# A change to a kernel

A Trainium2 kernel in raw Bass for eight cores. Each change is traced through the code before it is run; then its result is given, and at the end why.

## The inputs

From the reference program:

~~~python
D_MODEL = 1024
BATCH = 8
SEQ = 2048
DEPTH = 1
DEC_BATCH = 32
DEC_SEQ = 16
PAST_LEN = 1024
CHUNK = 64
HEAD_DIM = 64
N_Q_HEADS = (D_MODEL // 2) // HEAD_DIM
N_KV_HEADS = 2
GQA_GROUP = N_Q_HEADS // N_KV_HEADS
WINDOW = 128
WIN_CHUNKS = WINDOW // CHUNK
ATTN_WIDTH = N_Q_HEADS * HEAD_DIM
KV_WIDTH = N_KV_HEADS * HEAD_DIM
POOL_WINDOWS = (2, 4, 8, 16)
N_POOL_GROUPS = len(POOL_WINDOWS)
POOL_WIDTH = D_MODEL // 2
POOL_GROUP_WIDTH = POOL_WIDTH // N_POOL_GROUPS
POOL_PAD = max(POOL_WINDOWS) - 1
MIX_WIDTH = ATTN_WIDTH + POOL_WIDTH
IN_WIDTH = ATTN_WIDTH + 2 * KV_WIDTH + POOL_WIDTH
D_FF = ((8 * D_MODEL + 3 * 256 - 1) // (3 * 256)) * 256
PLE_DIM = 256
N_BUCKETS = 32
MAX_DISTANCE = 128
RMS_EPS = 1e-6
MASK_VALUE = -1e30
def setup_inputs(seed: int = 0) -> dict:
    key = jax.random.key(seed)
    ks = jax.random.split(key, 24)
    nrm = lambda k, shape, s=1.0: jax.random.normal(k, shape, jnp.float32) * s
    win_rows = min(WINDOW, PAST_LEN)
    return {
        "x_prompt": nrm(ks[0], (BATCH, SEQ, D_MODEL)),
        "x_sample": nrm(ks[1], (DEC_BATCH, DEC_SEQ, D_MODEL)),
        "cache_k": nrm(ks[2], (DEPTH, DEC_BATCH, win_rows, N_KV_HEADS, HEAD_DIM)),
        "cache_v": nrm(ks[3], (DEPTH, DEC_BATCH, win_rows, N_KV_HEADS, HEAD_DIM)),
        "state_pool": nrm(ks[4], (DEPTH, DEC_BATCH, POOL_PAD, POOL_WIDTH)),
        "p_prompt": nrm(ks[5], (DEPTH, BATCH, SEQ, PLE_DIM)),
        "p_sample": nrm(ks[6], (DEPTH, DEC_BATCH, DEC_SEQ, PLE_DIM)),
        "rel_bias_table": nrm(ks[7], (N_BUCKETS, N_Q_HEADS), 0.5),
        "g_mix_pre": 1.0 + nrm(ks[8], (DEPTH, D_MODEL), 0.05),
        "w_in": nrm(ks[9], (DEPTH, D_MODEL, IN_WIDTH), D_MODEL ** -0.5),
        "attn_sinks": nrm(ks[10], (DEPTH, N_Q_HEADS), 0.5),
        "w_pool": nrm(ks[11], (DEPTH, N_POOL_GROUPS, POOL_GROUP_WIDTH, POOL_GROUP_WIDTH), POOL_GROUP_WIDTH ** -0.5),
        "pool_scale": 1.0 + nrm(ks[12], (DEPTH, POOL_WIDTH), 0.05),
        "w_out": nrm(ks[13], (DEPTH, MIX_WIDTH, D_MODEL), MIX_WIDTH ** -0.5),
        "g_mix_post": 1.0 + nrm(ks[14], (DEPTH, D_MODEL), 0.05),
        "g_ffn_pre": 1.0 + nrm(ks[15], (DEPTH, D_MODEL), 0.05),
        "w_ffn_gate": nrm(ks[16], (DEPTH, D_MODEL, D_FF), D_MODEL ** -0.5),
        "w_ffn_up": nrm(ks[17], (DEPTH, D_MODEL, D_FF), D_MODEL ** -0.5),
        "w_ffn_down": nrm(ks[18], (DEPTH, D_FF, D_MODEL), D_FF ** -0.5),
        "g_ffn_post": 1.0 + nrm(ks[19], (DEPTH, D_MODEL), 0.05),
        "w_ple": nrm(ks[20], (DEPTH, PLE_DIM, D_MODEL), PLE_DIM ** -0.5),
        "w_ple_gate": nrm(ks[21], (DEPTH, D_MODEL, D_MODEL), D_MODEL ** -0.5),
    }
~~~

## The kernel

This version passes the check below. Parts that the changes do not touch are left out, as marked.

~~~python
import contextlib
import itertools
import math
import numpy as np
import concourse.bacc as bacc
import concourse.bass as bass
import concourse.mybir as mybir
from concourse.bass_utils import run_bass_kernel_spmd
F32 = mybir.dt.float32
BF16 = mybir.dt.bfloat16
AF = mybir.ActivationFunctionType
ALU = mybir.AluOpType
# ... lines 13 to 17 left out
DFF = 2816
NFC = DFF // 128
# ... lines 20 to 54 left out
class PsumCounts:
# ... lines 56 to 60 left out
        before = self.done[bank]
# ... lines 62 to 65 left out
    def bank(self, key):
        return self.place[key][0]
    def filled(self, key):
        return self.place[key][1]
def numbered(keys):
    return {k: n + 1 for n, k in enumerate(keys)}
def build_program():
    nc = bacc.Bacc("TRN2", target_bir_lowering=False)
    def din(name, shape):
        return nc.dram_tensor(name, list(shape), F32, kind="ExternalInput").ap()
    def dout(name, shape):
        return nc.dram_tensor(name, list(shape), F32, kind="ExternalOutput").ap()
# ... lines 78 to 107 left out
    gcol = {0: sb("gcol0", [128, 8], F32), 2: sb("gcol2", [128, 8], F32)}
    gb = sb("gb", [128, 1024], F32)
    hb_at = place["at"]
    hb = [sb("hb%d" % i, [128, 1024], BF16) for i in range(2)]
# ... lines 112 to 167 left out
    actT = sb("actT", [128, NFC, 384], BF16)
# ... lines 169 to 178 left out
    hT2 = nc.alloc_sbuf_tensor_at("hT2", [128, 8, 384], BF16, offset=tmp_at + 2048)
# ... lines 180 to 199 left out
    def rows_of(t):
        return 128 if t < 16 else NS
    def slot_of(t):
        return t // 2 if t < 16 else 7
    def slot_cols(t):
        a = (t % 2) * 128 if t < 16 else 256
        return a, a + rows_of(t)
# ... lines 207 to 211 left out
    GROUPS = ((0, 1, 2), (3, 4, 5), (6, 7, 8), (9, 10, 11), (12, 13), (14, 15, 16))
    GN = [sum(rows_of(t) for t in g) for g in GROUPS]
# ... lines 214 to 233 left out
    FP_BANK = {t: (0, 4)[j] if len(g) == 2 else (0, 2, 0)[j] if g[0] == 14 else (0, 2, 4)[j] for g in GROUPS for j, t in enumerate(g)}
# ... lines 235 to 240 left out
    def z_key(s, oc):
        return ("z", s, [z for z in ZG[s] if oc in z][0])
    def down_order(g):
        tiles, after = GROUPS[g], list(GROUPS[g + 1] if g < 5 else ())
        out = []
        for j, t in enumerate(tiles):
            now = after if j == len(tiles) - 1 else after[:1]
            out += [("norm", u) for u in now] + [("down", t)]
            after = after[len(now):]
        if g == 0:
            out = [("norm", 3), ("down", 0), ("down", 1), ("norm", 4), ("norm", 5), ("down", 2)]
        return out
    PT_AT = {g: {5 * j + 1 if g != 4 else 6 * j + 2: t for j, t in enumerate(GROUPS[g - 1])} for g in range(1, 6)}
    PR_AT = {g: {5 * j + 4 if g != 4 else 6 * j + 6: t for j, t in enumerate(GROUPS[g - 1])} for g in range(1, 6)}
    PT_AT[0], PR_AT[0] = {}, {}
    PT_AT[1], PR_AT[1] = {5 * t + 5: t for t in range(3)}, {5 * t + 8: t for t in range(3)}
    def stat(kind, n):
        base, ring_n, width = {"n1": (0, 4, 8), "mp": (32, 4, 8), "at": (64, 4, 16), "n2": (128, 4, 8), "fp": (160, 4, 8)}[kind]
# ... lines 259 to 264 stand in the diff
    rows_ring = itertools.cycle((6, 7))
    N_qk = numbered((s, oc, p) for s in range(8) for oc in ((4, 0, 1, 3) if s < 7 else (4, 0, 1, 2, 3)) for p in range(2 if s == 7 else 1))
    N_u = numbered((s, z[0], p) for s in range(8) for z in z_of(s, 5, 6, 7, 8) for p in range(2 if s == 7 else 1))
    PL = [((0, 1), (2, 3)) if s < 7 else ((0,), (1,), (2,), (3,)) for s in range(8)]
    N_pl = numbered((s, gs) for s in range(8) for gs in PL[s])
    N_exp = numbered((a, k) for a in range(NITEM) for k in range(4 if a < 32 else 1))
    WINDOWS = [[(s, 0)] if s < 7 else [(7, 0), (7, 1)] for s in range(8)]
    N_m = numbered((a, k) for a in range(NITEM) for k in range(4 if 2 <= a < 32 else 1))
    N_dt = numbered((w, gi) for s in range(8) for part in ((0, 1), (2, 3)) for w in WINDOWS[s] for gi in part)
    N_step = numbered((w, k) for s in range(8) for part in ((0, 1), (2, 3)) for w in WINDOWS[s] for k in part)
    def act_done(g, c):
        return NFC * g + c + 1
    with contextlib.ExitStack() as stack:
        def sem(name):
            return stack.enter_context(nc.semaphore(name))
        full = [sem("bank_full%d" % b) for b in range(8)]
        ld_identf = sem("ld_identf"); ld_invc = sem("ld_invc"); ld_gb = [sem("ld_gb%d" % i) for i in range(2)]; ld_gcol = [sem("ld_gcol%d" % i) for i in range(2)]
        ld_sink = sem("ld_sink"); ld_tab = sem("ld_tab"); ld_j2 = sem("ld_j2")
        st_rb = sem("st_rb"); ld_hk = sem("ld_hk")
        ld_wA = [sem("ld_wA%d" % i) for i in range(2)]
        ld_wpl = sem("ld_wpl"); ld_wo = sem("ld_wo"); ld_wpg = sem("ld_wpg"); ld_wpe = sem("ld_wpe")
        ld_wg = [sem("ld_wg%d" % i) for i in range(5)]
        ld_wu = [sem("ld_wu%d" % i) for i in range(5)]
        ld_wd = [sem("ld_wd%d" % i) for i in range(3)]
        ld_xn = [sem("ld_xn%d" % i) for i in range(3)]
        ld_xr = [sem("ld_xr%d" % i) for i in range(2)]
        st_x1 = [sem("st_x1%d" % i) for i in range(2)]
        ld_x1 = sem("ld_x1"); ld_x1g = sem("ld_x1g")
# ... lines 293 to 299 stand in the diff
        a_sq = {k: sem("a_sq_" + k) for k in KINDS}
        g_ep = {k: sem("g_ep_" + k) for k in KINDS}
        g_rs = {k: sem("g_rs_" + k) for k in KINDS}
        d_hT = {"n1": sem("d_h1"), "n2": sem("d_h2")}
        d_pn = sem("d_pn"); d_x1 = sem("d_x1"); g_hb = sem("g_hb"); d_hb = sem("d_hb"); a_hb = sem("a_hb")
        a_qk = sem("a_qk"); d_u = sem("d_u"); a_v = sem("a_v"); a_ck = sem("a_ck"); d_us = sem("d_us"); d_stg = sem("d_stg")
        g_step = sem("g_step"); d_fix = sem("d_fix"); d_dm = sem("d_dm"); d_dt = sem("d_dt"); d_uc = sem("d_uc"); a_pl = sem("a_pl")
        d_sk = sem("d_sk"); d_S = sem("d_S"); d_m = sem("d_m"); a_P = sem("a_P"); d_r = sem("d_r"); g_Pn = sem("g_Pn")
        d_pt0 = sem("d_pt0"); d_pt = sem("d_pt"); a_o = sem("a_o")
        a_sg = sem("a_sg"); d_sg = sem("d_sg"); d_act = sem("d_act"); d_fp = sem("d_fp"); d_x2 = sem("d_x2")
        a_x2b = sem("a_x2b"); a_x2T = sem("a_x2T"); d_pT = sem("d_pT"); a_sig = sem("a_sig"); d_t3 = sem("d_t3"); d_y = sem("d_y")
        def hb_done(n):
            return (d_hb, n + 1) if n < 4 else (a_hb, n - 3) if n < 20 else (g_hb, n - 19)
        block = stack.enter_context(nc.Block())
        def tensor(pe):
            def norm_transposes(kind, t, bank):
                n = t if kind == "n1" else 17 + t
                rows = rows_of(t)
                for s, v in P.take((kind, t), bank, (d_hT[kind], t + 1)):
                    pe.wait_ge(s, v)
                pe.wait_ge(*hb_done(n))
                for k in range(8):
                    m = pe.transpose(PSB[bank][:, k * 128:k * 128 + rows], hb[n % 2][0:rows, k * 128:(k + 1) * 128], ident[0:rows, 0:rows])
                m.then_inc(full[bank], 1)
            def proj(s, z):
                n = slot_len(s)
                bank = next(ring)
                last = 1 if s == 7 else 0
                done = (a_qk, N_qk[s, z[-1] if s == 7 or z != (1, 2) else 1, last]) if z[0] < 5 else (d_u, N_u[s, z[0], last])
                for sm, v in P.take(("z", s, z), bank, done):
                    pe.wait_ge(sm, v)
                pe.wait_ge(d_hT["n1"], 17 if s == 7 else 2 * s + 2)
                if s == 0:
                    pe.wait_ge(ld_wA[0 if z[0] < 5 else 1], 16)
# ... lines 334 to 337 left out
                m.then_inc(full[bank], 1)
            def v_rows(t):
# ... lines 340 to 354 left out
                m.then_inc(full[bank], 1)
            def last_rows(j):
                a, b_ = slot_cols(15 + j)
                for (pi, c1, c2) in ((0, 0, 512), (1, 512, 768)):
# ... lines 359 to 363 left out
                    m.then_inc(full[bank], 1)
            def pool_map(s):
# ... lines 366 to 369 left out
                for gs in PL[s]:
# ... lines 371 to 375 left out
                    m.then_inc(full[bank], 1)
            def scores(a):
# ... lines 378 to 384 left out
                if a < 32:
                    pe.wait_ge(a_qk, N_qk[a // 4, 3, 0])
                    for kv in range(2):
# ... lines 388 to 391 left out
                        m.then_inc(full[kv], 1)
                else:
# ... lines 394 to 399 left out
                    m.then_inc(full[0], 1)
            def p_transposes(a):
# ... lines 402 to 412 left out
                m.then_inc(full[2], 1)
            def p_times_v(a):
# ... lines 415 to 420 left out
                if a == 32:
                    pe.wait_ge(ld_vsc, 16)
                t = a // 2
                for kv in range(2):
                    if a < 32:
                        cols, vcols = slice(kv * 256, kv * 256 + 256), slice(kv * 64, kv * 64 + 128)
                        out = PF[2][:, 0:256]
                        if has_past(a):
                            pe.matmul(out, V[:, (t - 1) % 8, vcols], PnT0[:, cols], start=(kv == 0), stop=False)
                        m = pe.matmul(out, V[:, t % 8, vcols], PnT1[:, cols], start=(kv == 0 and not has_past(a)), stop=(kv == 1))
                    else:
                        cols, kvc = slice(kv * 64, kv * 64 + 64), slice(kv * 64, kv * 64 + 64)
                        pe.matmul(PF[2][kvc, 0:64], Vsc[:, a - 32, kvc], PnT0[:, cols], start=True, stop=False)
                        m = pe.matmul(PF[2][kvc, 0:64], Vsn[0:16, a - 32, kvc], PnT1[0:16, cols], start=False, stop=True)
                m.then_inc(full[2], 1)
            def sample_caches():
# ... lines 437 to 439 left out
                pe.wait_ge(ld_spx, 16)
# ... lines 441 to 443 left out
                m.then_inc(full[bank], 1)
# ... lines 445 to 447 left out
                pe.wait_ge(ld_ck, 16)
                for b in range(4):
                    m = pe.transpose(PSB[bank][:, b * 128:(b + 1) * 128], ckb[:, b, :], ident[:])
                m.then_inc(full[bank], 1)
            def w_out_rows(t):
# ... lines 453 to 458 left out
                for hf in range(2):
# ... lines 460 to 465 left out
                    m.then_inc(full[bank], 1)
            def gate_up(g, c):
# ... lines 468 to 474 left out
                if c == 0:
                    pe.wait_ge(d_hT["n2"], GROUPS[g][-1] + 1)
# ... lines 477 to 480 left out
                for k in range(8):
                    m = pe.matmul(PF[gbank][:, 0:n], wg[blk][:, k, cc:cc + 128], hT2[:, k, 0:n], start=(k == 0), stop=(k == 7))
                m.then_inc(full[gbank], 1)
# ... lines 484 to 487 left out
                for k in range(8):
                    m = pe.matmul(PF[ubank][:, 0:n], wu[blk][:, k, cc:cc + 128], hT2[:, k, 0:n], start=(k == 0), stop=(k == 7))
                m.then_inc(full[ubank], 1)
            def down(t, hf, c0=0, c1=NFC):
                g = [g for g in range(6) if t in GROUPS[g]][0]
                j = GROUPS[g].index(t)
                rows = rows_of(t)
# ... lines 495 to 498 left out
                for c in range(c0, c1):
                    if j == 0 and hf == 0:
                        pe.wait_ge(d_act, act_done(g, c))
                        if g == 0 and c in (0, 6, 14):
                            pe.wait_ge(ld_wd[(0, 6, 14).index(c)], 16)
                    m = pe.matmul(PF[bank + hf][0:rows, :], actT[:, c, j * 128:j * 128 + rows], wd(c)[:, hf * 512:(hf + 1) * 512],
                                  start=(c == 0), stop=(c == NFC - 1))
                if c1 == NFC:
                    m.then_inc(full[bank + hf], 1)
            def p_rows_transposes(t):
                rows = rows_of(t)
# ... lines 510 to 515 left out
                m.then_inc(full[bank], 1)
            def ple_transposes(t):
                rows = rows_of(t)
# ... lines 519 to 523 left out
                m.then_inc(full[4], 1)
                p_rows_transposes(t)
            def last_ple():
                rows = rows_of(16)
                for h in range(2):
# ... lines 529 to 533 left out
                    m.then_inc(full[2 + h], 1)
                for hf in range(2):
# ... lines 536 to 540 left out
                    m.then_inc(full[hf], 1)
                for h in range(2):
                    pe.wait_ge(a_x2T, 17 + h - DMA_T)
                    for hf in range(2):
# ... lines 545 to 549 left out
                        if h == 1:
                            m.then_inc(full[4 + hf], 1)
            def ple_rows(t):
                rows = rows_of(t)
                if t == 0:
                    pe.wait_ge(ld_wpg, 16); pe.wait_ge(ld_wpe, 16)
                for hf in range(2):
                    for s, v in P.take(("pe", t, hf), 6 + hf, (d_y, t + 1)):
                        pe.wait_ge(s, v)
                    if t < DMA_T:
                        pe.wait_ge(ld_pT[t % 2], 16 * (t // 2 + 1))
# ... lines 561 to 564 left out
                    m.then_inc(full[6 + hf], 1)
                if t < DMA_T:
                    pe.wait_ge(ld_x2T, 16 * (t + 1))
                else:
                    pe.wait_ge(a_x2T, t - DMA_T + 1)
                for hf in range(2):
# ... lines 571 to 574 left out
                    m.then_inc(full[4 + hf], 1)
# ... lines 576 to 579 left out
            pe.matmul(PF[bank][0:8, 0:256], tb32[0:32, :], oh[0:32, :], start=True, stop=True).then_inc(full[bank], 1)
            for j, i in enumerate((0, 2)):
                bank = next(ring)
                P.take(("gcol", i), bank, (d_gcol, j + 1))
                pe.wait_ge(ld_gcol[j], 16)
                pe.matmul(PF[bank][:, 0:8], gtmp2[j][0:8, :], identf[0:8, 0:8], start=True, stop=True).then_inc(full[bank], 1)
            pe.wait_ge(d_ident, 1)
            norm_transposes("n1", 0, next(ring))
            norm_transposes("n1", 1, next(ring))
# ... lines 589 to 591 left out
            for pi in (0, 2):
# ... lines 593 to 595 left out
                pe.matmul(PF[bank][:, 0:384], j2[:, 0, :], Hk[:, pi:pi + 2, :], start=True, stop=True).then_inc(full[bank], 1)
# ... lines 597 to 601 left out
            pe.matmul(PF[bank][:, 5:149], j2[:, 1, :], Hks[:], start=True, stop=True).then_inc(full[bank], 1)
            for n in range(STEPS):
# ... lines 604 to 608 left out
                if n == 0:
                    norm_transposes("n1", 2, next(ring))
                    norm_transposes("n1", 3, next(ring))
# ... lines 612 to 627 left out
                if n in TR1_AT:
                    norm_transposes("n1", TR1_AT[n], next(ring))
                if n in TR2_AT:
                    norm_transposes("n2", TR2_AT[n], next(ring))
# ... lines 632 to 639 left out
                        v_rows(2 * i + 2 + cc // 2)
                for c in GU_AT.get(n, ((), ()))[1]:
                    gate_up(0, c)
                if n == 27:
                    v_rows(16)
                if n in (28, 29):
                    last_rows(n - 28)
                if n in WO_AT and WO_AT[n] == 16:
                    w_out_rows(16)
            for g in range(6):
                for c in range(EARLY if g == 0 else 0, NFC):
                    gate_up(g, c)
                    if c in PT_AT[g] and PT_AT[g][c] >= DMA_T:
                        ple_transposes(PT_AT[g][c])
                    if c in PR_AT[g]:
                        ple_rows(PR_AT[g][c])
                for what, t in down_order(g):
# ... lines 657 to 663 stand in the diff
                        ple_rows(14)
                        down(16, 1)
                    elif t == 0:
                        for u in (0, 1):
                            for hf in range(2):
                                down(u, hf, 0, 14)
                        for hf in range(2):
                            down(0, hf, 14)
                    elif t == 1:
                        for hf in range(2):
                            down(1, hf, 14)
                    elif t == 2:
                        down(2, 1)
                    else:
                        down(t, 0)
                        down(t, 1)
            ple_transposes(15)
            p_rows_transposes(16)
            ple_rows(15)
            last_ple()
        block.tensor(tensor)
        def scalar(act):
            def full_of(key):
                act.wait_ge(full[P.bank(key)], P.filled(key))
            def row_squares(kind, t):
                rows = rows_of(t)
                n = t if kind == "n1" else 17 + t
                c = stat(kind, t)
                if kind == "n1":
                    src = xn[t % 3]
                    act.wait_ge(ld_xn[t % 3], 16 * (t // 3 + 1))
# ... lines 695 to 701 stand in the diff
            def norm_rows(kind, t):
                rows = rows_of(t)
                n = t if kind == "n1" else 17 + t
                c = stat(kind, t)
                src = xn[t % 3] if kind == "n1" else xn[0]
                act.wait_ge(g_rs[kind], t + 1)
                act.activation(out=hb[n % 2][0:rows, :], in_=src[0:rows, :], func=AF.Copy, scale=stats[0:rows, c + 4:c + 5]).then_inc(a_hb, 1)
            def mix_squares(t):
                rows = rows_of(t)
                c = stat("mp", t)
                if t == 0:
                    act.wait_ge(d_us, 1)
                for hf in range(2):
                    key = ("mp", t, hf)
                    full_of(key)
                    if t > 0:
                        act.wait_ge(a_sq["mp"], 2 * t + hf - 1)
# ... lines 719 to 784 left out
            def ffn_squares(t):
                rows = rows_of(t)
# ... lines 787 to 789 left out
                junk = x2b[:] if t < 14 else hT2[:].rearrange("p k t -> p (k t)")[:, 0:1024]
# ... lines 791 to 794 left out
            def last_squares(h):
# ... lines 796 to 798 left out
                junk = hT2[:].rearrange("p k t -> p (k t)")[:, 512 * h:512 * h + 512]
# ... lines 800 to 816 left out
            def ple_cast(t):
                rows = rows_of(t)
                act.wait_ge(d_x2, t + 1)
                if t > 0:
                    if t - 1 < DMA_T:
                        act.wait_ge(ld_x2T, 16 * t)
                    else:
                        full_of(("x2", t - 1))
                    act.wait_ge(d_t3, min(t, 14))
                if t < 14:
                    act.wait_ge(a_sq["fp"], [g[-1] + 1 for g in GROUPS if t in g][0])
                act.activation(out=x2b[0:rows, :], in_=xs2[t % 3][0:rows, :], func=AF.Copy).then_inc(a_x2b, 1)
            def ple_copy(t):
                rows = rows_of(t)
                full_of(("x2", t))
                if t > 0:
                    full_of(("pg", t - 1, 1))
                act.activation(out=x2T[:, :, 0:rows], in_=PSB[4].rearrange("p (k t) -> p k t", k=8)[:, :, 0:rows], func=AF.Copy).then_inc(a_x2T, 1)
            def ple_tanh(t):
# ... lines 836 to 842 stand in the diff
            act.dma_start(out=tb32[0:32, :], in_=table[:, :]).then_inc(ld_tab, 16)
            act.dma_start(out=oh[0:32, :], in_=c_onehot[:, :]).then_inc(ld_tab, 16)
            for j, gsrc in enumerate((g_mix_pre, g_ffn_pre)):
                act.dma_start(out=gtmp2[j][0:8, :], in_=bass.AP(tensor=gsrc.tensor, offset=0, ap=[[128, 8], [1, 128]])).then_inc(ld_gcol[j], 16)
            act.wait_ge(g_snk, 1)
            act.dma_start(out=snk[0:2, 0:4], in_=sinks_t[:, :]).then_inc(ld_sink, 16)
            act.dma_start(out=snk[2:10, 4:5], in_=bass.AP(tensor=sinks.tensor, offset=0, ap=[[1, 8], [1, 1]])).then_inc(ld_sink, 16)
            act.dma_start(out=sel[0:10, :], in_=c_sel[:, :]).then_inc(ld_sink, 16)
            act.dma_start(out=j2[:], in_=c_j2.rearrange("p (k q) -> p k q", k=2)).then_inc(ld_j2, 16)
            for t in range(2):
                row_squares("n1", t)
            act.wait_ge(d_rsb, 1)
            act.dma_start(out=rb_dram[:, :], in_=rsb[0:8, :]).then_inc(st_rb, 16)
            act.wait_ge(st_rb, 16)
            for hh in range(2):
                act.dma_start(out=Hk[hh * 64:(hh + 1) * 64, :, :], in_=bass.AP(tensor=rb_dram.tensor, offset=hh * 256, ap=[[1, 64], [512, 4], [1, 192]])).then_inc(ld_hk, 16)
            act.dma_start(out=Hks[:], in_=bass.AP(tensor=rb_dram.tensor, offset=48, ap=[[256, 8], [1, 16], [1, 144]])).then_inc(ld_hk, 16)
            for z in z_of(0, 4, 1, 3):
# ... lines 861 to 863 left out
            for n in range(STEPS):
# ... lines 865 to 887 left out
                if n in HB2_AT:
                    norm_rows("n2", HB2_AT[n])
# ... lines 890 to 897 left out
                if n in SQ2_AT:
                    row_squares("n2", SQ2_AT[n])
# ... lines 900 to 903 left out
            for g in range(6):
                after = GROUPS[g + 1] if g < 5 else ()
                next_at = (17,) if g == 0 else (15, 18)
                for c in range(EARLY if g == 0 else 0, NFC):
# ... lines 908 to 914 left out
                    if c in next_at and after:
                        row_squares("n2", after[next_at.index(c)])
                late = after[len(next_at):]
                for t in late[:1]:
                    row_squares("n2", t)
                for t in GROUPS[g]:
                    if t == 1:
                        row_squares("n2", late[1])
# ... lines 923 to 927 left out
                        last_squares(1)
                    else:
                        ffn_squares(t)
                    if t == 14:
                        ple_cast(14)
            ple_copy(15)
            last_cast(0)
            last_cast(1)
            ple_tanh(15)
            for h in range(2):
                last_copy(h)
            for h in range(2):
                last_tanh(h)
        block.scalar(scalar)
        def vector(dve):
            def full_of(key):
                dve.wait_ge(full[P.bank(key)], P.filled(key))
# ... lines 945 to 950 stand in the diff
                    s = slot_of(t)
                    dst = hT[s % 2]
                    if s >= 2:
                        full_of(z_key(s - 2, 8))
                else:
                    g = [g for g in range(6) if t in GROUPS[g]][0]
                    a = 128 * GROUPS[g].index(t)
                    b_ = a + rows
                    dst = hT2
                if kind == "n1" and t == 0:
                    dve.wait_ge(d_gcol, 2)
                dve.tensor_tensor(out=dst[:, :, a:b_], in0=PSB[P.bank(key)].rearrange("p (k t) -> p k t", k=8)[:, :, 0:rows],
                                  in1=gcol[0 if kind == "n1" else 2][:].unsqueeze(2).to_broadcast([128, 8, rows]), op=ALU.mult).then_inc(d_hT[kind], 1)
            def first_rows(t):
                dve.wait_ge(g_rs["n1"], t + 1)
                if t > 1:
                    full_of(("n1", t - 2))
                c = stat("n1", t)
                dve.tensor_scalar(out=hb[t % 2][:], in0=xn[t % 3][:], scalar1=stats[:, c + 4:c + 5], scalar2=None, op0=ALU.mult).then_inc(d_hb, 1)
            def mix_scale(t):
                rows = rows_of(t)
                if t == 0:
                    dve.wait_ge(ld_gb[0], 16)
                for hf in range(2):
                    mp = PF[P.bank(("mp", t, hf))][0:rows, :]
                    dve.wait_ge(a_sq["mp"], 2 * t + hf + 1)
                    dve.tensor_tensor(out=mp, in0=mp, in1=gb[0:rows, hf * 512:(hf + 1) * 512], op=ALU.mult).then_inc(d_pn, 1)
            def mix_residual(t):
                rows = rows_of(t)
# ... lines 980 to 982 left out
                for hf in range(2):
                    hs = slice(hf * 512, (hf + 1) * 512)
                    dve.wait_ge(d_pn, 2 * t + hf + 1)
                    dve.scalar_tensor_tensor(out=xr[t % 2][0:rows, hs], in0=PF[P.bank(("mp", t, hf))][0:rows, :], scalar=stats[0:rows, c + 4:c + 5],
                                             in1=xr[t % 2][0:rows, hs], op0=ALU.mult, op1=ALU.add).then_inc(d_x1, 1)
# ... lines 988 to 997 left out
            def window_diff(w, gi):
# ... lines 999 to 1001 left out
                if p == 1:
                    dve.scalar_tensor_tensor(out=dT[:, gi, 256:320].rearrange("p (b t) -> p b t", t=16), in0=win[:, 4 * gi:4 * gi + 4, 16:32],
                                             scalar=1.0 / POOL_W[gi], in1=uTs[:, 4 * gi:4 * gi + 4, 16:32],
                                             op0=ALU.mult, op1=ALU.subtract).then_inc(d_dt, 1)
                elif s > 0:
                    full_of(("pl", s - 1, PL[s - 1][-1]))
                    dve.scalar_tensor_tensor(out=dT[:, gi, 0:256], in0=win[:, gi, 16:272], scalar=1.0 / POOL_W[gi], in1=uT[:, gi, 16:272],
                                             op0=ALU.mult, op1=ALU.subtract).then_inc(d_dt, 1)
                else:
                    if gi == 0:
                        dve.wait_ge(ld_invc, 16)
                    dve.tensor_tensor(out=fixt[:, gi, :], in0=win[:, gi, 16:32], in1=invc[:, gi * 16:(gi + 1) * 16], op=ALU.mult).then_inc(d_fix, 1)
                    dve.scalar_tensor_tensor(out=dT[:, gi, 0:256], in0=win[:, gi, 16:272], scalar=1.0 / POOL_W[gi], in1=uT[:, gi, 16:272],
                                             op0=ALU.mult, op1=ALU.subtract).then_inc(d_dm, 1)
# ... lines 1016 to 1051 left out
            def state_rows(j):
                for (pi, c1, c2) in ((0, 0, 512), (1, 512, 768)):
                    key = ("stg", j, pi)
                    rows = rows_of(15 + j)
                    full_of(key)
                    dve.tensor_copy(out=xn[1 + j][0:rows, c1:c2], in_=PF[P.bank(key)][0:rows, 0:c2 - c1]).then_inc(d_stg, 1)
            def times_both(c):
# ... lines 1059 to 1061 left out
                dve.scalar_tensor_tensor(out=sg[:, 0:n], in0=sg[:, 0:n], scalar=1.0, in1=PF[P.bank(gk)][:, 0:n], op0=ALU.add, op1=ALU.mult).then_inc(d_sg, 1)
# ... lines 1063 to 1066 left out
                dve.scalar_tensor_tensor(out=actT[:, c, 0:n], in0=sg[:, 0:n], scalar=0.5, in1=PF[P.bank(uk)][:, 0:n], op0=ALU.mult, op1=ALU.mult).then_inc(d_act, 1)
            def times_up(g, c):
# ... lines 1069 to 1072 left out
                if c == 0 and g > 0:
                    full_of(("fp", GROUPS[g - 1][-1], 1))
                dve.tensor_tensor(out=actT[:, c, 0:n], in0=PF[P.bank(uk)][:, 0:n], in1=sg[:, 0:n], op=ALU.mult).then_inc(d_act, 1)
            def ffn_norm(t):
                rows = rows_of(t)
# ... lines 1078 to 1082 left out
                dve.scalar_tensor_tensor(out=pq[0:rows, :], in0=pq[0:rows, :], scalar=stats[0:rows, c + 4:c + 5], in1=gb[0:rows, :],
                                         op0=ALU.mult, op1=ALU.mult).then_inc(d_fp, 1)
# ... lines 1085 to 1087 left out
            def last_norm():
# ... lines 1089 to 1091 left out
                for h in range(2):
                    hs = slice(512 * h, 512 * h + 512)
                    pf = PF[P.bank(("fp", 16, h))][0:NS, :]
                    dve.scalar_tensor_tensor(out=pf, in0=pf, scalar=stats[0:NS, c + 4:c + 5], in1=gb[0:NS, hs], op0=ALU.mult, op1=ALU.mult).then_inc(d_fp, 1)
                    dve.wait_ge(d_fp, 17 + h)
                    dve.tensor_tensor(out=xs2[1][0:NS, hs], in0=pf, in1=xs2[1][0:NS, hs], op=ALU.add).then_inc(d_x2, 1)
            def last_add(h):
# ... lines 1099 to 1101 left out
                dve.scalar_tensor_tensor(out=PF[h][0:NS, :], in0=sig(16)[0:NS, hs], scalar=1.0, in1=PF[h][0:NS, :], op0=ALU.add, op1=ALU.mult).then_inc(d_t3, 1)
                dve.wait_ge(d_t3, 17 + h)
                dve.tensor_tensor(out=xs2[1][0:NS, hs], in0=PF[h][0:NS, :], in1=xs2[1][0:NS, hs], op=ALU.add).then_inc(d_y, 1)
            def ple_copy(t):
                rows = rows_of(t)
# ... lines 1107 to 1109 left out
                dve.tensor_scalar(out=pT[t % 2][:, :, 0:rows], in0=PSB[P.bank(("p", t))][:, 0:256].rearrange("p (k t) -> p k t", k=2)[:, :, 0:rows],
                                  scalar1=0.5, scalar2=None, op0=ALU.mult).then_inc(d_pT, 1)
            def ple_add(t):
                rows = rows_of(t)
                dve.wait_ge(a_sig, t + 1)
                full_of(("pe", t, 0)); full_of(("pe", t, 1))
                dve.scalar_tensor_tensor(out=PQ[3][0:rows, :], in0=sig(t)[0:rows, :], scalar=1.0, in1=PQ[3][0:rows, :],
                                         op0=ALU.add, op1=ALU.mult).then_inc(d_t3, 1)
                dve.wait_ge(d_t3, t + 1)
                dve.scalar_tensor_tensor(out=xs2[t % 3][0:rows, :], in0=PQ[3][0:rows, :], scalar=0.5 if t < DMA_T else 1.0, in1=xs2[t % 3][0:rows, :],
                                         op0=ALU.mult, op1=ALU.add).then_inc(d_y, 1)
# ... lines 1121 to 1126 left out
            for i in (0, 2):
                full_of(("gcol", i))
                dve.tensor_copy(out=gcol[i][:], in_=PF[P.bank(("gcol", i))][:, 0:8]).then_inc(d_gcol, 1)
# ... lines 1130 to 1138 left out
            dve.tensor_copy(out=bias[:, :, 0:1], in_=PF[P.bank(("sinks",))][:, 0:4].unsqueeze(2)).then_inc(d_bias, 1)
            dve.tensor_copy(out=bias_s[:], in_=PF[P.bank(("sinks",))][:, 4:149]).then_inc(d_bias, 1)
            dve.wait_ge(d_bias, 4)
            for n in range(STEPS):
# ... lines 1143 to 1161 left out
                if n in TR2_AT:
                    norm_cols("n2", TR2_AT[n])
# ... lines 1164 to 1166 left out
                if n == 3:
                    dve.wait_ge(ld_wpl, 32)
                    dve.tensor_tensor(out=wpl[:], in0=wplf[:], in1=psb[:], op=ALU.mult).then_inc(d_wpl, 1)
# ... lines 1170 to 1191 left out
            for g in range(6):
                for c in range(EARLY if g == 0 else 0, NFC):
# ... lines 1194 to 1198 left out
                for what, t in down_order(g):
                    if what == "norm":
                        norm_cols("n2", t)
# ... lines 1202 to 1214 left out
        def gpsimd(pool):
            def full_of(key):
                pool.wait_ge(full[P.bank(key)], P.filled(key))
            def rstd(kind, t):
                rows = rows_of(t)
                c = stat(kind, t)
                if kind == "mp" or (kind, t) == ("fp", 16):
                    pool.wait_ge(a_sq[kind], 2 * (t + 1) if kind == "mp" else 18)
                    pool.tensor_scalar(out=stats[0:rows, c + 2:c + 3], in0=stats[0:rows, c:c + 1], scalar1=stats[0:rows, c + 1:c + 2], scalar2=EPS,
                                       op0=ALU.add, op1=ALU.add).then_inc(g_ep[kind], 1)
                else:
                    pool.wait_ge(a_sq[kind], t + 1)
                    pool.tensor_scalar(out=stats[0:rows, c + 2:c + 3], in0=stats[0:rows, c:c + 1], scalar1=EPS, scalar2=None,
                                       op0=ALU.add).then_inc(g_ep[kind], 1)
                pool.wait_ge(g_ep[kind], t + 1)
                pool.tensor_tensor(out=stats[0:rows, c + 4:c + 5], in0=stats[0:rows, c + 2:c + 3], in1=stats[0:rows, HALF:HALF + 1],
                                   op=ALU.pow).then_inc(g_rs[kind], 1)
# ... lines 1232 to 1238 left out
            def window_sum(w, k):
# ... lines 1240 to 1244 left out
                if k == 0:
# ... lines 1246 to 1249 left out
                    elif s > 0:
# ... lines 1251 to 1254 left out
                                   op=ALU.add).then_inc(g_step, 1)
            def normalise(a):
                nk = keys_of(a)[1]
                c0 = stat("at", a)
                np_ = 4 if a < 32 else 1
                pool.wait_ge(d_r, a + 1)
                if a > 1:
                    full_of(("T", a - 2))
                if a == 0:
                    pool.wait_ge(d_clear, 3)
                k0 = first_col(a)
                pool.tensor_tensor(out=Pn[a % 2][:, 0:np_, k0:k0 + nk], in0=Sb[a % 2][:, 0:np_, 1:1 + nk],
                                   in1=stats[:, c0 + 8:c0 + 8 + np_].unsqueeze(2).to_broadcast([128, np_, nk]), op=ALU.mult).then_inc(g_Pn, 1)
            def norm_rows(kind, t):
                rows = rows_of(t)
                n = t if kind == "n1" else 17 + t
                c = stat(kind, t)
# ... lines 1272 to 1278 stand in the diff
            def x1_load(t):
                pool.wait_ge(*hb_done(16 + t))
                pool.wait_ge(st_x1[t % 2], 16 * (t // 2 + 1))
                pool.dma_start(out=xn[0][0:rows_of(t), :], in_=sc_x[t, 0:rows_of(t), :]).then_inc(ld_x1g, 16)
            def p_load(t):
                if t > 1 and t - 2 < DMA_T:
                    pool.wait_ge(ld_pT[t % 2], 16 * (t // 2))
                elif t > 1:
                    full_of(("p", t - 2))
                src = p_p[t * 128:(t + 1) * 128, :] if t < 16 else p_s[:, :]
                pool.dma_start(out=pbf[t % 2][0:rows_of(t), :], in_=src).then_inc(ld_p[t % 2], 16)
            pool.memset(snk[0:10, :], 0.0).then_inc(g_snk, 1)
            pool.memset(uT[:, :, 0:16], 0.0).then_inc(g_init, 1)
            pool.memset(stats[:, HALF:HALF + 1], -0.5).then_inc(g_half, 1)
            pool.dma_start(out=wA[:, :, 0:640], in_=w_in_v[:, :, 0:640]).then_inc(ld_wA[0], 16)
            pool.wait_ge(g_half, 1)
            for t in range(2):
# ... lines 1296 to 1301 left out
            pool.dma_start(out=ckb[:], in_=ck.rearrange("b k c -> k b c")).then_inc(ld_ck, 16)
            for n in range(STEPS):
# ... lines 1304 to 1312 left out
                if n in HB2_AT:
                    rstd("n2", HB2_AT[n])
                if n == 1:
                    pool.dma_start(out=wo[:], in_=w_out.rearrange("(k p) c -> p k c", p=128)).then_inc(ld_wo, 16)
                    pool.dma_start(out=Vsc[:], in_=cv.rearrange("b k c -> k b c")).then_inc(ld_vsc, 16)
# ... lines 1318 to 1338 left out
            for g in range(6):
                before = GROUPS[g - 1] if g > 0 else ()
                after = GROUPS[g + 1] if g < 5 else ()
                for t in before:
                    p_load(t + 2)
                for t in after:
                    norm_rows("n2", t)
# ... lines 1346 to 1353 left out
                for t in GROUPS[g]:
# ... lines 1355 to 1358 left out
        def sync(sp):
            def xn_load(t):
                if t >= 3:
                    sp.wait_ge(*hb_done(t - 3))
                src = x_p[t * 128:(t + 1) * 128, :] if t < 16 else x_s[:, :]
                sp.dma_start(out=xn[t % 3][0:rows_of(t), :], in_=src).then_inc(ld_xn[t % 3], 16)
            def xr_load(t):
# ... lines 1366 to 1368 left out
                sp.dma_start(out=xr[t % 2][0:rows_of(t), :], in_=src).then_inc(ld_xr[t % 2], 16)
            def x1_store(t):
                sp.wait_ge(d_x1, 2 * (t + 1))
                sp.dma_start(out=sc_x[t, 0:rows_of(t), :], in_=xr[t % 2][0:rows_of(t), :]).then_inc(st_x1[t % 2], 16)
            def x1_load(t):
                sp.wait_ge(*hb_done(16 + t if t > 0 else 15))
                sp.wait_ge(st_x1[t % 2], 16 * (t // 2 + 1))
                sp.dma_start(out=xn[0][0:rows_of(t), :], in_=sc_x[t, 0:rows_of(t), :]).then_inc(ld_x1, 16)
            def xs_load(t):
                if t >= 3:
                    sp.wait_ge(st_y[t % 3], 16 * (t // 3))
                sp.wait_ge(st_x1[t % 2], 16 * (9 if t == 2 else t // 2 + 1))
                sp.dma_start(out=xs2[t % 3][0:rows_of(t), :], in_=sc_x[t, 0:rows_of(t), :]).then_inc(ld_xs[t % 3], 16)
            def ple_transposes(t):
                sp.wait_ge(ld_p[t % 2], 16 * (t // 2 + 1))
                if t > 1:
                    sp.wait_ge(full[P.bank(("pe", t - 2, 1))], P.filled(("pe", t - 2, 1)))
                sp.dma_start(out=pT[t % 2][:], in_=pbf[t % 2][:], transpose=True).then_inc(ld_pT[t % 2], 16)
                sp.wait_ge(a_x2b, t + 1)
# ... lines 1388 to 1393 stand in the diff
                sp.dma_start(out=dst, in_=xs2[t % 3][0:rows_of(t), :]).then_inc(st_y[t % 3], 16)
            xn_load(0)
            sp.dma_start(out=identf[:], in_=c_ident[:, :]).then_inc(ld_identf, 16)
            xn_load(1)
            sp.dma_start(out=invc[:], in_=c_invc[:, :]).then_inc(ld_invc, 16)
            sp.wait_ge(ld_wA[0], 16)
            xn_load(2)
            xn_load(3)
            sp.wait_ge(ld_wA[1], 16)
            xn_load(4)
            xn_load(5)
            xn_load(6)
            sp.dma_start(out=wplf[:], in_=w_pool.rearrange("g d e -> d g e")).then_inc(ld_wpl, 16)
            sp.dma_start(out=psb[:], in_=bass.AP(tensor=pool_scale.tensor, offset=0, ap=[[0, 128], [128, 4], [1, 128]])).then_inc(ld_wpl, 16)
            sp.dma_start(out=spx[0:15, :, :], in_=spool.rearrange("b t c -> t b c")).then_inc(ld_spx, 16)
            xr_load(0)
            sp.dma_start(out=gb[:], in_=bass.AP(tensor=g_mix_post.tensor, offset=0, ap=[[0, 128], [1, 1024]])).then_inc(ld_gb[0], 16)
            sp.wait_ge(d_wpl, 1)
            xr_load(1)
            for t in range(7, 27):
# ... lines 1414 to 1421 left out
                if t == 18:
                    x1_load(0)
                if 2 <= t - 8 <= 16:
                    xr_load(t - 8)
                if t == 22:
                    sp.wait_ge(d_stg, 2)
                    sp.dma_start(out=nk_p[:, :], in_=xn[1][:, 0:128]).then_inc(st_kv, 16)
                    sp.dma_start(out=nv_p[:, :], in_=xn[1][:, 128:256]).then_inc(st_kv, 16)
                    sp.dma_start(out=npool_p[:, :], in_=xn[1][113:128, 256:768]).then_inc(st_kv, 16)
                    sp.wait_ge(d_stg, 4)
                    sp.dma_start(out=nk_s[:, :], in_=xn[2][0:NS, 0:128]).then_inc(st_kv, 16)
                    sp.dma_start(out=nv_s[:, :], in_=xn[2][0:NS, 128:256]).then_inc(st_kv, 16)
                    for b in range(4):
                        sp.dma_start(out=npool_s[b, :, :], in_=xn[2][16 * b + 1:16 * b + 16, 256:768]).then_inc(st_kv, 16)
            sp.wait_ge(d_pn, 34)
            sp.dma_start(out=gb[:], in_=bass.AP(tensor=g_ffn_post.tensor, offset=0, ap=[[0, 128], [1, 1024]])).then_inc(ld_gb[1], 16)
            sp.wait_ge(st_kv, 16 * 9)
# ... lines 1439 to 1452 stand in the diff
                sp.wait_ge(d_y, 17 + h)
                sp.dma_start(out=y_s[:, 512 * h:512 * h + 512], in_=xs2[1][0:NS, 512 * h:512 * h + 512]).then_inc(st_y[1], 16)
            for s_ in range(3):
                sp.wait_ge(st_y[s_], 16 * (len([t for t in range(17) if t % 3 == s_]) + (s_ == 1)))
        block.sync(sync)
    return nc
_PROG = None
def kernel(x_prompt, x_sample, cache_k, cache_v, state_pool, p_prompt, p_sample, rel_bias_table,
           g_mix_pre, w_in, attn_sinks, w_pool, pool_scale, w_out, g_mix_post, g_ffn_pre,
           w_ffn_gate, w_ffn_up, w_ffn_down, g_ffn_post, w_ple, w_ple_gate):
    global _PROG
    f = lambda a: np.ascontiguousarray(np.asarray(a, dtype=np.float32))
    x_prompt, x_sample = f(x_prompt), f(x_sample)
    consts = _consts()
    heads = [h for j in range(4) for h in (j, 4 + j)]
    rows = np.concatenate([np.arange(64 * h, 64 * h + 64) for h in heads])
    cols = np.concatenate([rows, np.arange(512, 1280)])
    rows = np.concatenate([rows, np.arange(512, 1024)])
    shared = {
        "table": f(rel_bias_table), "g_mix_pre": f(g_mix_pre), "g_mix_post": f(g_mix_post),
        "g_ffn_pre": f(g_ffn_pre), "g_ffn_post": f(g_ffn_post), "w_in": f(w_in)[0][:, cols], "sinks": f(attn_sinks).reshape(1, 8), "sinks_t": f(attn_sinks).reshape(4, 2).T,
# ... lines 1474 to 1478 left out
    ck, cv, sp = f(cache_k)[0], f(cache_v)[0], f(state_pool)[0]
# ... lines 1480 to 1504 left out
~~~

## The check

Each version is built for the chip and then run in the instruction-level simulator with its race detector on. The run must end, and the outputs must be finite and agree with the reference within bounds. A version can fail by a data race, a semaphore race, a deadlock, NaN or inf, wrong values, a read of memory that it has not written, or a refusal by the build. The simulator fills memory that was never written with NaN and refuses most reads of bytes that still belong to an earlier tile. The race detector takes semaphore waits and drains, with what follows from them, as order. Queue order serves between TensorE's matmuls and transposes, except in the row-tile case below; on another engine it does not order a compute instruction's write after an earlier compute instruction's read, whatever the distance. It also counts as data races, when nothing orders them, two engines on one PSUM bank and 32-partition quadrant, reads included; two matmuls from different row tiles of one tiling mode into one bank and quadrant; and two Pool instructions in which different Q7 cores both read or both write the same 16 partitions, the cores being counted from each operand's start partition. A wait on an engine's compute instruction covers its earlier compute instructions. Most reads of SBUF or PSUM bytes last written under another tensor's name are refused, padding included.

## Change 1, to the kernel above

~~~diff
--- before.py
+++ after.py
@@ -259,6 +259,7 @@
         return base + width * (n % ring_n)
     X1_SP = (0, 1, 2, 4, 5)
     DMA_T = 14
+    DMA_N = 3
     HALF = 255
     P = PsumCounts()
     ring = itertools.chain((3, 4, 5, 6, 7) * 5, itertools.cycle((3, 4, 5)))
@@ -293,7 +294,7 @@
         ld_xs = [sem("ld_xs%d" % i) for i in range(3)]
         st_y = [sem("st_y%d" % i) for i in range(3)]
         ld_p = [sem("ld_p%d" % i) for i in range(2)]
-        ld_x2T = sem("ld_x2T"); ld_pT = [sem("ld_pT%d" % i) for i in range(2)]; ld_ck = sem("ld_ck"); ld_vsc = sem("ld_vsc"); ld_spx = sem("ld_spx"); st_kv = sem("st_kv")
+        ld_x2T = sem("ld_x2T"); ld_h2 = sem("ld_h2"); ld_pT = [sem("ld_pT%d" % i) for i in range(2)]; ld_ck = sem("ld_ck"); ld_vsc = sem("ld_vsc"); ld_spx = sem("ld_spx"); st_kv = sem("st_kv")
         d_ident = sem("d_ident"); d_gcol = sem("d_gcol"); d_wpl = sem("d_wpl"); d_clear = sem("d_clear"); d_rsb = sem("d_rsb"); d_bias = sem("d_bias")
         d_zero = sem("d_zero"); g_init = sem("g_init"); g_half = sem("g_half"); g_snk = sem("g_snk")
         KINDS = ("n1", "mp", "n2", "fp")
@@ -657,7 +658,6 @@
                     if what == "norm":
                         if t == 5:
                             down(2, 0)
-                        norm_transposes("n2", t, 6 + GROUPS[g + 1].index(t) % 2)
                     elif t == 16:
                         ple_transposes(14)
                         down(16, 0)
@@ -695,7 +695,9 @@
                 else:
                     src = xn[0]
                     act.wait_ge(*((ld_x1, 16 * (X1_SP.index(t) + 1)) if t in X1_SP else (ld_x1g, 16 * (t - len([u for u in X1_SP if u < t]) + 1))))
-                if n > 1:
+                if n - 19 >= DMA_N:
+                    act.wait_ge(ld_h2, 16 * (n - 19 - DMA_N + 1))
+                elif n > 1:
                     full_of(("n1", n - 2) if n - 2 < 17 else ("n2", n - 19))
                 act.activation(out=hb[n % 2][0:rows, :], in_=src[0:rows, :], func=AF.Square, scale=1.0 / 32.0,
                                accum_out=stats[0:rows, c:c + 1]).then_inc(a_sq[kind], 1)
@@ -836,7 +838,7 @@
                 rows = rows_of(t)
                 full_of(("pg", t, 0)); full_of(("pg", t, 1))
                 if t == 14:
-                    full_of(("n2", 16))
+                    act.wait_ge(ld_h2, 16 * (17 - DMA_N))
                 if t > 14:
                     act.wait_ge(d_t3, t)
                 act.activation(out=sig(t)[0:rows, :], in_=PQ[2][0:rows, :], func=AF.Tanh, scale=0.5).then_inc(a_sig, 1)
@@ -945,6 +947,13 @@
             def norm_cols(kind, t):
                 rows = rows_of(t)
                 key = (kind, t)
+                if kind == "n2" and t >= DMA_N:
+                    g = [g for g in range(6) if t in GROUPS[g]][0]
+                    a = 128 * GROUPS[g].index(t)
+                    cols = hT2[:, :, a:a + rows]
+                    dve.wait_ge(ld_h2, 16 * (t - DMA_N + 1))
+                    dve.tensor_tensor(out=cols, in0=cols, in1=gcol[2][:].unsqueeze(2).to_broadcast([128, 8, rows]), op=ALU.mult).then_inc(d_hT[kind], 1)
+                    return
                 full_of(key)
                 if kind == "n1":
                     a, b_ = slot_cols(t)
@@ -1272,7 +1281,9 @@
                 src = xn[t % 3] if kind == "n1" else xn[0]
                 rstd(kind, t)
                 pool.wait_ge(g_rs[kind], t + 1)
-                if n > 1:
+                if n - 19 >= DMA_N:
+                    pool.wait_ge(ld_h2, 16 * (n - 19 - DMA_N + 1))
+                elif n > 1:
                     full_of(("n1", n - 2) if n - 2 < 17 else ("n2", n - 19))
                 pool.tensor_tensor(out=hb[n % 2][0:rows, :], in0=src[0:rows, :], in1=stats[0:rows, c + 4:c + 5].to_broadcast([rows, 1024]),
                                    op=ALU.mult).then_inc(g_hb, 1)
@@ -1388,6 +1399,12 @@
                 if t > 0:
                     sp.wait_ge(full[P.bank(("pg", t - 1, 1))], P.filled(("pg", t - 1, 1)))
                 sp.dma_start(out=x2T[:], in_=x2b[:], transpose=True).then_inc(ld_x2T, 16)
+            def norm_transposes(t):
+                g = [g for g in range(6) if t in GROUPS[g]][0]
+                a = 128 * GROUPS[g].index(t)
+                sp.wait_ge(*hb_done(17 + t))
+                sp.wait_ge(full[P.bank(("u", g - 1, NFC - 1))], P.filled(("u", g - 1, NFC - 1)))
+                sp.dma_start(out=hT2[:, :, a:a + rows_of(t)], in_=hb[(17 + t) % 2][0:rows_of(t), :], transpose=True).then_inc(ld_h2, 16)
             def y_store(t):
                 sp.wait_ge(d_y, t + 1)
                 dst = y_p[t * 128:(t + 1) * 128, :] if t < 16 else y_s[:, :]
@@ -1439,14 +1456,19 @@
             x1_load(4)
             xs_load(0)
             xs_load(1)
+            norm_transposes(3)
             x1_load(5)
             xs_load(2)
+            norm_transposes(4)
+            norm_transposes(5)
             for g in range(1, 6):
                 for t in GROUPS[g - 1]:
                     if t < DMA_T:
                         ple_transposes(t)
                     y_store(t)
                     xs_load(t + 3)
+                for t in GROUPS[g + 1] if g < 5 else ():
+                    norm_transposes(t)
             for t in (14, 15):
                 y_store(t)
             for h in range(2):
~~~

### Trace

**Step 1. Hunks, in order.**
- Constant `DMA_N = 3`.
- One new semaphore, `ld_h2`.
- PE's `norm_transposes("n2", t, 6 + ...)` is removed from the `down_order` loop, with its takes on banks 6 and 7.
- ACT `row_squares`: for `n - 19 >= 3` the wait on the ("n2", n-19) transpose becomes a wait on `ld_h2`.
- ACT `ple_tanh(14)`: `full_of(("n2", 16))` becomes `ld_h2 >= 16*14`.
- DVE `norm_cols`: for n2 tiles t >= 3 it waits on `ld_h2` and scales `hT2` in place.
- Pool `norm_rows`: the same guard change as `row_squares`.
- SP: new `norm_transposes(t)`, a DMA transpose from `hb` into `hT2[:, :, a:a+rows]`, +16 on `ld_h2`.
- SP: calls for 3, 4, 5 in the prologue, and for group g+1 inside the `for g` loop.

**Step 2. Removed PE transposes.** `down_order(0)` gives norms 3, 4, 5; later groups give 6 to 16. That is 14 tiles, all now on SP. Tiles 0 to 2 remain on PE through `TR2_AT`, as far as that omitted table shows. The printed readers of `P.bank(("n2", t))` with t >= 3 are `row_squares`, `norm_rows`, `ple_tanh` and `norm_cols`; all four are changed. Banks 6 and 7 lose a user together with its take, so the next take sees the earlier user. PE still reads `hT2` only after `pe.wait_ge(d_hT["n2"], GROUPS[g][-1] + 1)`. This hunk leaves no unmatched printed wait.

**Step 3. Counts and buffers.** Tile 3 has n = 20, `hb[0]`; tile 4 has n = 21, `hb[1]`; tile 5 has n = 22, `hb[0]`. Writers of `hb` for tile 5 wait `16*(22-19-3+1) = 16`, meant as T3. For tile 16, n = 33, the wait is `16*12`, meant as T14. `norm_cols(3)` waits 16, `norm_cols(16)` waits 224, and `ple_tanh(14)` waits 16*14 = 224. The numbers agree if the DMAs land in the order 3, 4, 5, and so on.

**Step 4. Operands.** `hb` is BF16 with 128 rows, 64 for tile 16; both are multiples of 16. The destination starts at column 0, 128 or 256, in bytes 0, 256 or 512, all multiples of 32 relative to `hT2`. The source is [rows, 1024] and the destination [128, 8, rows], like the existing `x2T` transpose except that its rows are 384 columns apart. The Trainium skill requires an SP or ACT issuer, an SBUF destination and a 2-byte dtype; all hold. All printed transposes are on SP, so the hazard of two transposing streams is not opened by these lines. The DVE multiply has one SBUF tensor of 128 partitions, written to the same addresses, with `gcol[2]` broadcast, both from partition 0.

**Step 5. Is `hT2` overwritten too early?** T6 waits `("u", 1, 21)`. That is the last matmul of group 1 reading `hT2`, and its gate matmul precedes it on PE. T3 waits `("u", 0, 21)`. A wait on a compute instruction covers its engine's earlier compute instructions, so this closes. The bytes of `hb` are complete by `hb_done(17 + t)`, for t = 3 `g_hb >= 1`.

**Step 6. Can SP block for ever?** In the prologue T3 waits u(0, 21). `x1_load(5)` stands behind it. ACT calls `row_squares(5)` only at t == 1 in the down phase, after its gate-up loop, so u(0, 21) does not need it. T5 then needs `norm_rows(5)`, which needs T3 and that load; both precede it. In the g = 1 loop, `y_store(2)` needs `ple_rows(2)` at c = 18, before u(1, 21). T6 and T7 follow; `row_squares(8)` waits for T6, and T8 waits for `norm_rows(8)`. At g = 4, tile 16 waits for T14, which is ahead of it on SP. No cycle is visible in the printed lines.

**Step 7. Which DMA satisfies a wait on `ld_h2`?** One semaphore counts all 14 transposes, while `hb` has two slots. Can T4 be issued before T3 has landed? SP's lines after T3 are `x1_load(5)`, `xs_load(2)`, then T4.
- `x1_load(5)` waits `hb_done(21)`, which is `norm_rows(4)`, and a store semaphore.
- `norm_rows(4)` has n = 21 and n - 19 = 2, so its guard is `full_of(("n2", 2))`, not `ld_h2`. Its `row_squares(4)` has the same guard and needs `x1_load(4)`, which needs only `hb_done(20)`.
- `xs_load(2)` waits `st_x1[0]`.
- T4 waits `hb_done(21)` and u(0, 21), already met by T3's own wait.

Nothing here waits for T3's completion. T3 and T4 can therefore be in flight together, each adding 16 to `ld_h2`.

**Step 8. A middle trip.** In the g = 1 loop, tiles 6 and 7 use `hb[1]` and `hb[0]`. Their `row_squares` run at c = 15 and c = 18, guarded by T4 (32) and T5 (48). Both `hb` tiles can be ready before u(1, 21); SP then issues T6 and T7 back to back, with no wait on `ld_h2` between. `norm_cols(6)` waits 64 and `row_squares(8)` waits 64, both meaning T6. T7's early engine increments can fill that count. In the last group T14 and T15 can overlap in the same way.

**Step 9. Does the SP queue order the completions?** By the Trainium skill's page on DMA, completion is not FIFO per issuing engine, and two in-flight DMAs sharing one semaphore can let a wait for 16·(k+1) pass before DMA k has landed. So `dve.wait_ge(ld_h2, 16 * (t - DMA_N + 1))` at t = 3 can be met by a mix of T3's and T4's increments. The consequence would be a scaling of unwritten columns of `hT2`, but the count itself is what goes wrong first. The neighbouring transposes differ: `ld_pT` is split by t % 2, and `ld_x2T` is serialised, since the next `x2b` cast waits `ld_x2T >= 16*t`.

**Step 10. Weighing.** No printed line shows a deadlock or an illegal operand. The wait on `ld_h2 >= 16` in `norm_cols(3)`, with T4 unordered against T3, is the earliest fault, and it recurs in each group. A data race on `hT2` or `hb` follows from the same ambiguity. The doubt left is whether the detector treats transposes of one SP queue as ordered; the skill gives no support for that. The forecast is a semaphore race on `ld_h2`.

Verdict before the run: it fails with a semaphore race (chance of passing: 22 in 100).

### Result

The version failed with a semaphore race.

~~~text
SemaphoreRace: SP (I-9883) increments semaphore 156:ld_h2 from 16 to 32 and is not ordered after DVE (I-8563)'s wait for it >= 16, which can be met by SP (I-9875) (incremented it to 16) and also by this update: on hardware the wait may pass after either.
~~~

## Trying a fix

Steps 7 and 9 found this: I-9875 is T3, I-9883 is T4, and I-8563 is `norm_cols(3)`. The repair puts each increment after the previous transpose has landed. A wait inside `norm_transposes` does so for all 14 tiles, including step 8's T6 with T7, and leaves every count unchanged.

~~~diff
--- before.py
+++ after.py
@@ -1404,4 +1404,6 @@
                 a = 128 * GROUPS[g].index(t)
                 sp.wait_ge(*hb_done(17 + t))
+                if t > DMA_N:
+                    sp.wait_ge(ld_h2, 16 * (t - DMA_N))
                 sp.wait_ge(full[P.bank(("u", g - 1, NFC - 1))], P.filled(("u", g - 1, NFC - 1)))
                 sp.dma_start(out=hT2[:, :, a:a + rows_of(t)], in_=hb[(17 + t) % 2][0:rows_of(t), :], transpose=True).then_inc(ld_h2, 16)
~~~

T4 is now issued only after SP has seen `ld_h2` at 16, so its update follows the increments that `norm_cols(3)` counts. The same holds up to T16, and 224 then covers both `hb` slots for `ple_tanh(14)`. The new wait depends only on a transpose already issued, so it adds no cycle. The remaining risk is a hidden fault in an overlapping buffer or in the layout of the 64-row transpose. A pass is likely. Chance of passing: 83 in 100.

The patched version passed the check.

The run confirms that holding each transpose for the previous one removes the race; it was not run on a chip. The patch cures the fault and gives up the overlap of neighbouring transposes such as T3 and T4; a semaphore per `hb` slot should keep it, since the next writer of a slot already waits for that slot's transpose; that version was not run. "224 then covers both `hb` slots" is nothing new: 14 × 16 is the full total. That `sig(14)` lies in `hb` is a guess at left-out lines.

## Why change 1 failed

The deciding rule is in the Trainium skill's DMA page: DMAs in flight that share a semaphore can fill each other's count. Before the change PE made these transposes, and the waits on `full` counted instructions that complete in program order. A chip can be harmed: stale `hT2` columns could be scaled, then overwritten unscaled by the late transpose, or `hb[0]` rewritten while still being read. Not run.

The trace in hindsight. The forecast was right; step 7 decided it, with step 9 supplying the rule.

Step 7: "which needs only `hb_done(20)`" is false, since `x1_load(4)` also waits for `st_x1[0]` at 48; the conclusion stands. Step 9: "unwritten columns" is false, since columns 0 to 127 of `hT2` already held group 0's tile, read by `gate_up(0, c)`, so the data would be stale.

Step 2 rested partly on the omitted `TR2_AT`. The result settles step 10's doubt: one SP queue is not taken as completion order. The data race named there was not reported first; in the patched version a count of 16·k on `ld_h2` means that the first k transposes have landed, so the printed waits kept their numbers.

To carry over. When several DMAs can be in flight on one semaphore, check for each intermediate wait whether every increment that it does not count is ordered after it, or after the increments that it counted; issue order on one queue does not supply that. Waiting for the previous DMA before issuing the next is enough. Rotating semaphores is enough only if something gives that order at each reuse.
